# A change to a kernel

A Trainium2 kernel in Tile. Each change is traced through the code before it is run; then its result is given, and at the end why.

## The inputs

From the reference program:

~~~python
D_MODEL = 2048
BATCH = 1
SEQ = 512
DEPTH = 1
HEAD_DIM = 64
MIX_WIDTH = D_MODEL
A_WIDTH = MIX_WIDTH // 4
A_HEADS = A_WIDTH // HEAD_DIM
A_KV_HEADS = 2
CMP_BLOCK = 32
CMP_STRIDE = 16
SEL_BLOCK = 64
SEL_TOPK = 16
SEL_LOCAL = 2
NSA_WINDOW = 512
Q_CHUNK = 128
FORCE_BONUS = 1.0e4
B_WIDTH = MIX_WIDTH // 2
B_HEADS = 4
B_HEAD_DIM = B_WIDTH // B_HEADS
CONV_WIDTH = 4
MLSTM_CHUNK = 64
C_WIDTH = MIX_WIDTH - A_WIDTH - B_WIDTH
C_HEADS = C_WIDTH // HEAD_DIM
C_KV_HEADS = 2
SWA_WINDOW = 128
BAND_BLOCK = 128
NEG_INF = -1.0e30
EPS = 1.0e-6
IN_SPLITS = (
    A_WIDTH,
    A_KV_HEADS * HEAD_DIM,
    A_KV_HEADS * HEAD_DIM,
    A_KV_HEADS * HEAD_DIM,
    A_KV_HEADS * HEAD_DIM,
    A_KV_HEADS * HEAD_DIM,
    A_KV_HEADS * HEAD_DIM,
    A_HEADS * 3,
    A_WIDTH,
    2 * B_WIDTH,
    B_WIDTH,
    B_HEADS,
    B_HEADS,
    B_WIDTH,
    B_WIDTH,
    C_WIDTH,
    C_KV_HEADS * HEAD_DIM,
    C_KV_HEADS * HEAD_DIM,
    C_WIDTH,
)
~~~

The reference program's inputs, by name, type and shape:

~~~text
x: float32 [1, 512, 2048]
norm_g: float32 [1, 2048]
w_in: float32 [1, 2048, 8224]
w_out: float32 [1, 2048, 2048]
cmp_pe_k: float32 [1, 32, 64]
cmp_w1_k: float32 [1, 2048, 64]
cmp_w2_k: float32 [1, 64, 64]
cmp_pe_v: float32 [1, 32, 64]
cmp_w1_v: float32 [1, 2048, 64]
cmp_w2_v: float32 [1, 64, 64]
mlstm_conv_w: float32 [1, 4, 2048]
mlstm_conv_b: float32 [1, 2048]
mlstm_i_bias: float32 [1, 4]
mlstm_f_bias: float32 [1, 4]
mlstm_norm_g: float32 [1, 1024]
swa_sinks: float32 [1, 8]
final_norm_g: float32 [2048]
~~~

## The kernel

This version passes the check below.

~~~python
from contextlib import ExitStack
import numpy as np
import concourse.bass as bass
import concourse.tile as tile
from concourse import mybir
from concourse._compat import with_exitstack
import concourse._compat as _compat
def _warn_once_fixed(msg, *args, **kwargs):
    kwargs.pop("level", None)
    pass
_compat.warn_once_per_call_stack = _warn_once_fixed
_compat.log.warn_once_per_call_stack = _warn_once_fixed
try:
    import concourse.bass as _b
    _b.log.warn_once_per_call_stack = _warn_once_fixed
except Exception:
    pass
F32 = mybir.dt.float32
F32R = mybir.dt.float32r
AF = mybir.ActivationFunctionType
OP = mybir.AluOpType
AX = mybir.AxisListType
T, D, P = 512, 2048, 128
NU = 46
KT = D // P
NT = T // P
EPS = 1e-6
NEG = -1.0e30
C_ID, C_DM, C_CM, C_CP, C_CS, C_VA, C_TR, C_SL, C_N = 0, 128, 640, 896, 1024, 1152, 1156, 1668, 2180
def make_consts():
    c = np.zeros((P, C_N), np.float32)
    p = np.arange(P)[:, None]
    c[:, C_ID:C_DM] = np.eye(P)
    dist = 384 + p - np.arange(512)[None]
    c[:, C_DM:C_CM] = np.where(dist >= 0, -dist, NEG)
    dist = 128 + p - np.arange(256)[None]
    c[:, C_CM:C_CP] = np.where((dist >= 0) & (dist < 128), -dist, NEG)
    t = (np.arange(NT)[None] * P + p)
    i = np.arange(32)
    vis = (i[None, None] * 16 + 31 <= t[:, :, None]) & (i < 31)
    c[:, C_CP:C_CS] = np.where(vis, 0.0, NEG).reshape(P, 128)
    c[:, C_CS:C_VA] = np.where(p <= np.arange(P)[None], 0.0, NEG)
    c[:, C_VA:C_TR] = vis.any(-1)
    c[:, C_TR:C_SL] = p <= np.arange(512)[None]
    for h in range(4):
        c[h, C_SL + h * P:C_SL + (h + 1) * P] = 1.0
    return c
@with_exitstack
def hymba_layer(ctx, tc, x, norm_g, w_in, w_out, pe_k, w1_k, w2_k, pe_v, w1_v, w2_v, conv_w, conv_b,
                i_bias, f_bias, mnorm_g, sinks, final_g, consts, out):
    nc = tc.nc
    PE, ACT, DVE, POOL, SP = nc.tensor, nc.scalar, nc.vector, nc.gpsimd, nc.sync
    cp = ctx.enter_context(tc.tile_pool(name="cp", bufs=1))
    big = ctx.enter_context(tc.tile_pool(name="big", bufs=8))
    ws = ctx.enter_context(tc.tile_pool(name="ws", bufs=3))
    ar = ctx.enter_context(tc.tile_pool(name="ar", bufs=NU))
    sm = ctx.enter_context(tc.tile_pool(name="sm", bufs=4))
    ps = ctx.enter_context(tc.tile_pool(name="ps", bufs=4, space=bass.MemoryType.PSUM))
    ctx.enter_context(tc.manual_schedule())
    def U(name, dt=F32):
        return ar.tile([P, 516], dt, tag="u", name=name)
    def WK(name):
        return ps.tile([P, 512], F32, tag="wk", bufs=4, name=name)
    def ACC(name):
        return ps.tile([P, 512], F32, tag="acc", bufs=4, name=name)
    def S(name, n, bufs=4):
        return sm.tile([P, n], F32, tag=name, bufs=bufs, name=name)
    def f(ap):
        return ap.bitcast(F32)
    epst = cp.tile([P, 1], F32, name="epst")
    DVE.memset(epst, EPS)
    def rsqrt(y, q, n_mean, tag):
        n = q.shape[-1]
        s = S(tag + "s", n, 2)
        v = S(tag + "v", n, 2)
        t = S(tag + "t", n, 2)
        ACT.activation(s, q, AF.Sqrt, scale=1.0 / n_mean, bias=epst)
        DVE.tensor_scalar(v, q, 1.0 / n_mean, EPS, op0=OP.mult, op1=OP.add)
        DVE.reciprocal(y, s)
        DVE.tensor_mul(t, v, y)
        DVE.tensor_mul(t, t, y)
        DVE.tensor_scalar(t, t, -0.5, 1.5, op0=OP.mult, op1=OP.add)
        DVE.tensor_mul(y, y, t)
    def hilo(src, hi, lo, hi_eng=None):
        if hi_eng is DVE:
            DVE.tensor_copy(hi, src)
        else:
            ACT.copy(hi, src)
        DVE.tensor_tensor(lo, src, f(hi), op=OP.subtract)
    RAW, WH, WL = {}, {}, {}
    class Group:
        def __init__(self, name, w, segs, mode, evac, kps=2):
            self.name, self.w, self.segs, self.mode, self.evac, self.kps = name, w, segs, mode, evac, kps
            self.n = sum(b - a for a, b in segs)
    def dma_piece(g, i, eng=None):
        kps = g.kps
        raw = ws.tile([P, kps, g.n], F32, tag="raw", bufs=3, name="raw")
        o = 0
        for a, b in g.segs:
            src = g.w[i * kps * P:(i + 1) * kps * P, a:b]
            SP.dma_start(raw[:, :, o:o + b - a], src.rearrange("(k p) c -> p k c", p=P))
            o += b - a
        RAW[g.name, i] = raw
    def split_piece(g, i):
        raw = RAW.pop((g.name, i))
        per = max(1, 512 // g.n) if g.n <= 256 else 1
        his, los = [], []
        for j in range(0, g.kps, per):
            t = {}
            def hi_(j=j, t=t):
                if g is outs[3] and i * g.kps + j >= KT - TAIL:
                    t["h"] = U("wth", F32R)[:, None, :512]
                    t["l"] = U("wtl", F32R)[:, None, :512]
                else:
                    t["h"] = ws.tile([P, per, g.n], F32R, tag="wh", bufs=6, name="wh")
                    t["l"] = ws.tile([P, per, g.n], F32R, tag="wl", bufs=6, name="wl")
                for q in range(per):
                    k = i * g.kps + j + q
                    if g.mode == "O":
                        ACT.copy(t["h"][:, q], raw[:, j + q])
                    else:
                        ACT.activation(t["h"][:, q], raw[:, j + q], AF.Copy, scale=gcol[:, k:k + 1])
            def lo_(j=j, t=t):
                for q in range(per):
                    k = i * g.kps + j + q
                    if g.mode == "O":
                        DVE.tensor_tensor(t["l"][:, q], raw[:, j + q], f(t["h"][:, q]), op=OP.subtract)
                    else:
                        DVE.scalar_tensor_tensor(t["l"][:, q], raw[:, j + q], gcol[:, k:k + 1], f(t["h"][:, q]),
                                                 op0=OP.mult, op1=OP.subtract)
                    WH[g.name, k] = t["h"][:, q]
                    WL[g.name, k] = t["l"][:, q]
            his.append(hi_)
            los.append(lo_)
        return his, los
    lanes = []
    def step():
        for l in list(lanes):
            try:
                next(l)
            except StopIteration:
                lanes.remove(l)
    def start(gen):
        lanes.append(gen)
        return gen
    def finish(*gens):
        while any(g in lanes for g in gens):
            step()
    ident = cp.tile([P, P], F32, name="ident")
    gcol = cp.tile([P, KT], F32, name="gcol")
    warm = S("warm", 1)
    ACT.activation(warm, epst, AF.Sqrt)
    g0 = Group("g0", w_in[0], [(896, 1024), (1152, 1304), (7584, 7712), (4888, 4896)], "T", None)
    X = {}
    def load_x(t):
        X[t] = [U(f"x{t}_{c}") for c in range(4)]
        for c in range(4):
            SP.dma_start(X[t][c][:, :512], x[0, t * P:(t + 1) * P, c * 512:(c + 1) * 512])
    hTh = [big.tile([P, 4, T], F32R, tag="b4", name=f"hTh{c}") for c in range(4)]
    hTl = [big.tile([P, 4, T], F32R, tag="b4", name=f"hTl{c}") for c in range(4)]
    def HH(k, a=0, b=T):
        return hTh[k // 4][:, k % 4, a:b]
    def HL(k, a=0, b=T):
        return hTl[k // 4][:, k % 4, a:b]
    G0H, G0L, G0R = {}, {}, {}
    def g0_dma(i):
        raw = ws.tile([P, 2, 416], F32, tag="raw", bufs=3, name="raw")
        o = 0
        for a, b in g0.segs:
            src = w_in[0, i * 2 * P:(i + 1) * 2 * P, a:b].rearrange("(k p) c -> p k c", p=P)
            (SP if b - a > 16 else POOL).dma_start(raw[:, :, o:o + b - a], src)
            o += b - a
        G0R[i] = raw
    def g0_split(i):
        raw = G0R.pop(i)
        for j in range(2):
            k = 2 * i + j
            if k < 14:
                hi, lo = U("g0h", F32R), U("g0l", F32R)
            else:
                hi = ws.tile([P, 1, 512], F32R, tag="wh", bufs=6, name="g0h")[:, 0]
                lo = ws.tile([P, 1, 512], F32R, tag="wl", bufs=6, name="g0l")[:, 0]
            ACT.activation(hi[:, :416], raw[:, j], AF.Copy, scale=gcol[:, k:k + 1])
            DVE.scalar_tensor_tensor(lo[:, :416], raw[:, j], gcol[:, k:k + 1], f(hi[:, :416]),
                                     op0=OP.mult, op1=OP.subtract)
            G0H[k], G0L[k] = hi, lo
    def x_norm(t):
        ssq = S("xssq", 4, 2)
        junk = WK("junk")
        for c in range(4):
            xc = X[t][c][:, :512]
            ACT.activation(junk, xc, AF.Square, accum_out=ssq[:, c:c + 1])
        v = S("xq", 1, 2)
        DVE.tensor_reduce(v, ssq, axis=AX.X, op=OP.add)
        r = S("xr", 1, 2)
        rsqrt(r, v, D, "x")
        for c in range(4):
            xc = X[t][c][:, :512]
            if c % 2:
                ACT.activation(xc, xc, AF.Copy, scale=r)
            else:
                DVE.tensor_scalar(xc, xc, r, None, op0=OP.mult)
    def x_transpose(t, c):
        p = WK("xT")
        for b in range(4):
            PE.transpose(p[:, b * P:(b + 1) * P], X[t][c][:, b * P:(b + 1) * P], ident)
        pv = p.rearrange("p (b t) -> p b t", b=4)
        hi = hTh[c][:, :, t * P:(t + 1) * P]
        ACT.copy(hi, pv)
        DVE.tensor_tensor(hTl[c][:, :, t * P:(t + 1) * P], pv, f(hi), op=OP.subtract)
    ngrow = U("ngrow")
    SP.dma_start(ngrow[:KT, :P], norm_g[0].rearrange("(k p) -> k p", p=P))
    POOL.dma_start(ident, consts[:, C_ID:C_DM])
    load_x(0)
    for i in range(3):
        g0_dma(i)
    p = WK("gT")
    PE.transpose(p[:, :KT], ngrow[:KT, :P], ident[:KT, :KT])
    ACT.copy(gcol, p[:, :KT])
    hw = WK("warm")
    for _ in range(20):
        PE.transpose(hw[:, :P], ident, ident)
    x_norm(0)
    g0_split(0)
    g0_dma(3)
    load_x(1)
    VG = {}
    for c in range(4):
        x_transpose(0, c)
    accs = {}
    def g0_mm(t, k):
        if k == 0:
            accs[t] = ACC("acc")
        acc, s = accs[t], (t * P, (t + 1) * P)
        PE.matmul(acc[:, :416], HH(k, *s), G0H[k][:, :416], start=(k == 0), stop=False)
        PE.matmul(acc[:, :416], HH(k, *s), G0L[k][:, :416], start=False, stop=False)
        PE.matmul(acc[:, :416], HL(k, *s), G0H[k][:, :416], start=False, stop=(k == KT - 1))
        if k == KT - 1:
            VG[t] = U(f"vg{t}")
            ACT.copy(VG[t][:, :416], acc[:, :416])
    for k in range(8):
        if k % 2 == 0 and k < 6:
            g0_split(k // 2 + 1)
            if k < 4:
                g0_dma(4 + k // 2)
        if k == 2:
            x_norm(1)
        if k == 6:
            g0_dma(6)
        g0_mm(0, k)
    for c in range(4):
        x_transpose(1, c)
    g0_split(4)
    g0_dma(7)
    for k in range(8):
        if k == 1:
            g0_split(5)
            load_x(2)
        if k == 3:
            g0_split(6)
        if k == 5:
            g0_split(7)
        g0_mm(1, k)
    for t in (0, 1):
        for k in range(8, 16):
            g0_mm(t, k)
            if t == 0 and k == 10:
                x_norm(2)
                load_x(3)
            if t == 1 and k >= 12:
                x_transpose(2, k - 12)
    def g0_rest(early):
        for t in (2, 3):
            for k in range(KT):
                g0_mm(t, k)
                if t == 2 and k == 5:
                    x_norm(3)
                if t == 2 and k >= 12:
                    x_transpose(3, k - 12)
                if t == 3 and k in (3, 8):
                    early(k)
        G0H.clear()
        G0L.clear()
    dmast = cp.tile([P, 512], F32, name="dmast")
    cmast = cp.tile([P, 256], F32, name="cmast")
    cpmask = cp.tile([P, 128], F32, name="cpmask")
    csmask = cp.tile([P, 128], F32, name="csmask")
    visany = cp.tile([P, 4], F32, name="visany")
    sel, tri, prow = U("sel"), U("tri"), U("prow")
    POOL.dma_start(sel[:4, :512], consts[:4, C_SL:C_N])
    POOL.dma_start(tri[:, :512], consts[:, C_TR:C_SL])
    bias8 = cp.tile([P, 8], F32, name="bias8")
    POOL.dma_start(bias8[:, 0:4], i_bias[0:1, :].to_broadcast([P, 4]))
    POOL.dma_start(bias8[:, 4:8], f_bias[0:1, :].to_broadcast([P, 4]))
    POOL.dma_start(prow[0:64, :P], conv_w[0].rearrange("i (c p) -> (i c) p", p=P))
    POOL.dma_start(prow[64:80, :P], conv_b[0].rearrange("(c p) -> c p", p=P))
    POOL.dma_start(prow[80:88, :P], mnorm_g[0].rearrange("(c p) -> c p", p=P))
    POOL.dma_start(prow[88:104, :P], pe_k[0].rearrange("(l a) d -> l (a d)", a=2))
    POOL.dma_start(prow[104:120, :P], pe_v[0].rearrange("(l a) d -> l (a d)", a=2))
    for tl, a, b in ((csmask, C_CS, C_VA), (dmast, C_DM, C_CM), (cmast, C_CM, C_CP), (cpmask, C_CP, C_CS),
                     (visany, C_VA, C_TR)):
        POOL.dma_start(tl, consts[:, a:b])
    sinkb = cp.tile([P, 8], F32, name="sinkb")
    POOL.dma_start(sinkb, sinks[0:1, :].to_broadcast([P, 8]))
    nsink = cp.tile([P, 8], F32, name="nsink")
    pcol = cp.tile([P, 120], F32, name="pcol")
    w2k = cp.tile([64, 128], F32, name="w2k")
    w2v = cp.tile([64, 64], F32, name="w2v")
    for o in (0, 64):
        POOL.dma_start(w2k[:, o:o + 64], w2_k[0])
    POOL.dma_start(w2v, w2_v[0])
    B = {}
    def gates():
        p = WK("pT")
        PE.transpose(p[:, :120], prow[:120, :P], ident[:120, :120])
        ACT.copy(pcol, p[:, :120])
        DVE.tensor_scalar(nsink, sinkb, -1.0, None, op0=OP.mult)
        g = cp.tile([P, 4, 8], F32, name="gif")
        for t in range(4):
            DVE.tensor_add(g[:, t], VG[t][:, 408:416], bias8)
        fp = g[:, :, 4:8]
        def W(name):
            return cp.tile([P, 4, 4], F32, name=name)
        na, e, u, l, um, lf = W("g_na"), W("g_e"), W("g_u"), W("g_l"), W("g_um"), W("g_lf")
        DVE.scalar_tensor_tensor(na, fp, -1.0, fp, op0=OP.mult, op1=OP.max)
        ACT.activation(e, na, AF.Exp, scale=-1.0)
        DVE.tensor_scalar(u, e, 1.0, None, op0=OP.add)
        ACT.activation(l, u, AF.Ln)
        DVE.tensor_scalar(um, u, -1.0, None, op0=OP.add)
        DVE.tensor_tensor(um, e, um, op=OP.subtract)
        DVE.reciprocal(na, u)
        DVE.tensor_mul(um, um, na)
        DVE.tensor_add(l, l, um)
        DVE.tensor_scalar(u, fp, 0.0, None, op0=OP.min)
        DVE.tensor_tensor(lf, u, l, op=OP.subtract)
        for _ in range(5):
            yield
        bp, ip = WK("bp"), WK("ip")
        for i in range(4):
            PE.matmul(bp[:4, i * P:], lf[:, i, :], tri[:, :512 - i * P], start=(i == 0), stop=(i == 3))
        for i in range(4):
            PE.transpose(ip[:4, i * P:(i + 1) * P], g[:, i, 0:4], ident)
        brow, arow, c0, c1 = U("brow"), U("arow"), U("cm0"), U("cm1")
        ACT.copy(brow[:4, :512], bp[:4])
        DVE.tensor_tensor(arow[:4, :512], ip[:4], brow[:4, :512], op=OP.subtract)
        yield
        src, dst = arow, c0
        d = 1
        while d < T:
            DVE.tensor_copy(dst[:4, :d], src[:4, :d])
            DVE.tensor_tensor(dst[:4, d:512], src[:4, d:512], src[:4, :512 - d], op=OP.max)
            src, dst = dst, (c1 if dst is c0 else c0)
            d *= 2
            yield
        negm, emr = U("negm"), U("emr")
        DVE.tensor_scalar(negm[:4, :512], src[:4, :512], 0.0, -1.0, op0=OP.max, op1=OP.mult)
        DVE.tensor_tensor(emr[:4, :512], negm[:4, :512], brow[:4, :512], op=OP.subtract)
        ACT.activation(emr[:4, :512], emr[:4, :512], AF.Exp)
        yield
        p = WK("acp")
        for i in range(4):
            PE.transpose(p[:, 4 * i:4 * i + 4], arow[:4, i * P:(i + 1) * P], ident[:4, :4])
        for i in range(4):
            PE.transpose(p[:, 16 + 4 * i:20 + 4 * i], emr[:4, i * P:(i + 1) * P], ident[:4, :4])
        cols = cp.tile([P, 32], F32, name="gcols")
        ACT.copy(cols, p[:, :32])
        B["a"] = lambda i, h: cols[:, 4 * i + h:4 * i + h + 1]
        B["e"] = lambda i, h: cols[:, 16 + 4 * i + h:17 + 4 * i + h]
        B["negm"] = negm
    def ev_bv(pair):
        B["v", pair] = {}
        def ev(t, acc):
            hi = U("vh", F32R)[:, :516].rearrange("p (h e) -> p h e", h=2)
            lo = U("vl", F32R)[:, :516].rearrange("p (h e) -> p h e", h=2)
            av = acc.rearrange("p (h e) -> p h e", h=2)
            ACT.copy(hi[:, :, :256], av)
            DVE.tensor_tensor(lo[:, :, :256], av, f(hi[:, :, :256]), op=OP.subtract)
            DVE.memset(f(hi[:, :, 256:]), 1.0)
            DVE.memset(f(lo[:, :, 256:]), 0.0)
            B["v", pair][t] = (hi, lo)
        return ev
    def ev_qk(h):
        xs = {}
        def ev(c, acc):
            xs[c] = U("cx")
            ACT.copy(xs[c][:, :512], acc)
            if c == 3:
                B["head", h] = start(head(h, xs))
        return ev
    def head(h, xs):
        qk = {}
        for c in range(4):
            ct = 2 * h + c if c < 2 else 8 + 2 * h + c - 2
            xc, y = xs.pop(c), U("cy")
            ACT.activation(y[:, :512], xc[:, :512], AF.Identity, scale=pcol[:, 48 + ct:49 + ct],
                           bias=pcol[:, 64 + ct:65 + ct])
            yield
            for s in (1, 2, 3):
                w = pcol[:, (3 - s) * 16 + ct:(3 - s) * 16 + ct + 1]
                DVE.scalar_tensor_tensor(y[:, s:512], xc[:, :512 - s], w, y[:, s:512], op0=OP.mult, op1=OP.add)
            ACT.activation(xc[:, :512], y[:, :512], AF.Tanh, scale=0.5)
            yield
            DVE.scalar_tensor_tensor(y[:, :512], xc[:, :512], 1.0, y[:, :512], op0=OP.add, op1=OP.mult)
            hi, lo = U("qkh", F32R), U("qkl", F32R)
            hilo(y[:, :512], hi[:, :512], lo[:, :512])
            qk[c] = (hi, lo)
            yield
        yield
        yield
        mb = WK("mb")
        PE.matmul(mb, sel[:4, h * P:(h + 1) * P], B["negm"][:4, :512], start=True, stop=True)
        yield
        d4, off = U("d4"), [U("off0"), U("off1")]
        offv = [off[0][:, 0:384], off[1][:, 0:256], off[1][:, 256:384], None]
        for i in range(4):
            DVE.scalar_tensor_tensor(d4[:, i * P:(i + 1) * P], mb[:, i * P:(i + 1) * P], B["a"](i, h), csmask,
                                     op0=OP.add, op1=OP.min)
            if i < 3:
                ACT.activation(offv[i], mb[:, (i + 1) * P:], AF.Exp, bias=B["a"](i, h))
        ACT.activation(d4[:, :512], d4[:, :512], AF.Exp)
        yield
        yield
        PH, PL = [], []
        for i in range(4):
            sp = WK("sp")
            n = 512 - i * P
            mm = []
            for c in range(2):
                (qh, ql), (kh, kl) = qk[c], qk[2 + c]
                ks = slice(i * P, (i + 1) * P)
                qs = slice(i * P, 512)
                mm += [(kh[:, ks], qh[:, qs]), (kh[:, ks], ql[:, qs]), (kl[:, ks], qh[:, qs])]
            for j, (a, b) in enumerate(mm):
                PE.matmul(sp[:, :n], a, b, start=(j == 0), stop=(j == 5))
            yield
            pf = U("pf")
            DVE.scalar_tensor_tensor(pf[:, :P], sp[:, :P], 1.0 / 64, d4[:, i * P:(i + 1) * P], op0=OP.mult, op1=OP.mult)
            if i < 3:
                DVE.scalar_tensor_tensor(pf[:, P:n], sp[:, P:n], 1.0 / 64, offv[i], op0=OP.mult, op1=OP.mult)
            hi, lo = U("ph", F32R), U("pl", F32R)
            hilo(pf[:, :n], hi[:, :n], lo[:, :n])
            PH.append(hi)
            PL.append(lo)
            yield
        qk.clear()
        del d4, off, offv
        for t in range(4):
            o = WK("num")
            hs = slice((h % 2) * 256, (h % 2) * 256 + 256)
            for i in range(t + 1):
                b = slice((t - i) * P, (t - i + 1) * P)
                vh, vl = B["v", h // 2][i]
                PE.matmul(o[:, :258], PH[i][:, b], vh[:, h % 2], start=(i == 0), stop=False)
                PE.matmul(o[:, :258], PH[i][:, b], vl[:, h % 2], start=False, stop=False)
                PE.matmul(o[:, :258], PL[i][:, b], vh[:, h % 2], start=False, stop=(i == t))
            yield
            dn = S("dn", 1)
            DVE.tensor_scalar(dn, o[:, 256:257], -1.0, None, op0=OP.mult)
            DVE.tensor_tensor(dn, dn, o[:, 256:257], op=OP.max)
            DVE.tensor_scalar(dn, dn, B["e"](t, h), 2.0, op0=OP.max, op1=OP.mult)
            rec = S("rec", 1)
            DVE.reciprocal(rec, dn)
            if ("hb", h // 2, t) not in B:
                B["hb", h // 2, t] = U("hb")
            ACT.activation(B["hb", h // 2, t][:, hs], o[:, :256], AF.Copy, scale=rec)
            yield
    def ev_bo(pair):
        ssq = S("bssq", 8, 2)
        def ev(t, acc):
            hb = B["hb", pair, t]
            th = U("bth")
            ACT.activation(th[:, :512], acc, AF.Tanh, scale=0.5)
            DVE.scalar_tensor_tensor(hb[:, :512], th[:, :512], 1.0, hb[:, :512], op0=OP.add, op1=OP.mult)
            if t == 3:
                B["hbT", pair] = start(hb_post(pair, ssq))
        return ev
    def hb_post(pair, ssq):
        yield
        for t in range(4):
            hb, th = B["hb", pair, t], U("bsq")
            for q in range(2):
                ACT.activation(th[:, q * 256:(q + 1) * 256], hb[:, q * 256:(q + 1) * 256], AF.Square,
                               accum_out=ssq[:, 2 * t + q:2 * t + q + 1])
            yield
        r = S("br", 8, 2)
        rsqrt(r, ssq, 256, "b")
        DVE.tensor_scalar(r, r, 0.5, None, op0=OP.mult)
        yield
        for t in range(4):
            hb = B["hb", pair, t]
            for q in range(2):
                s = slice(q * 256, (q + 1) * 256)
                DVE.tensor_scalar(hb[:, s], hb[:, s], r[:, 2 * t + q:2 * t + q + 1], None, op0=OP.mult)
            if t % 2:
                yield
        yield
        yield
        for c in range(4):
            p = WK("hbT")
            for t in range(4):
                PE.transpose(p[:, t * P:(t + 1) * P], B["hb", pair, t][:, c * P:(c + 1) * P], ident)
            o = U("hbT")
            ACT.activation(o[:, :512], p, AF.Copy, scale=pcol[:, 80 + 4 * pair + c:81 + 4 * pair + c])
            B["hbTt", pair, c] = o
            yield
        for t in range(4):
            B.pop(("hb", pair, t))
    MIX = {}
    def ev_bz(pair):
        def ev(c, acc):
            th = U("zth")
            ACT.activation(th[:, :512], acc, AF.Tanh, scale=0.5)
            DVE.scalar_tensor_tensor(th[:, :512], th[:, :512], 1.0, acc, op0=OP.add, op1=OP.mult)
            start(bz_post(pair, c, th))
        return ev
    def bz_post(pair, c, th):
        o = B.pop(("hbTt", pair, c))
        DVE.tensor_mul(o[:, :512], o[:, :512], th[:, :512])
        hi, lo = U("mixh", F32R), U("mixl", F32R)
        hilo(o[:, :512], hi[:, :512], lo[:, :512])
        MIX[4 + 4 * pair + c] = (hi, lo)
        return
        yield
    Q2, K2, Z = {}, {}, {}
    def ev_q(nm):
        def ev(c, acc):
            for q in range(2):
                h = 2 * c + q
                t = U("q2", F32R)
                sc = 2.0 ** (h - 2)
                pp = acc[64 * q:64 * q + 64, :]
                ACT.activation(t[0:64, :512], pp, AF.Copy, scale=sc)
                DVE.scalar_tensor_tensor(t[64:128, :512], pp, sc, f(t[0:64, :512]), op0=OP.mult, op1=OP.subtract)
                Q2[nm, h] = t
        return ev
    def ev_z(nm):
        def ev(c, acc):
            th = U("z")
            ACT.activation(th[:, :512], acc, AF.Tanh, scale=0.5)
            DVE.scalar_tensor_tensor(th[:, :512], th[:, :512], 1.0, acc, op0=OP.add, op1=OP.mult)
            Z[nm, c] = th
        return ev
    def k_dup(nm, kf):
        for g in range(2):
            hi, lo = U("k2h", F32R), U("k2l", F32R)
            rows = slice(64 * g, 64 * g + 64)
            for o in (0, 64):
                ACT.copy(hi[o:o + 64, :512], kf[rows, :512])
            for o in (0, 64):
                DVE.tensor_tensor(lo[o:o + 64, :512], kf[rows, :512], f(hi[rows, :512]), op=OP.subtract)
            K2[nm, g] = (hi, lo)
            yield
    KV = {}
    def ev_kv(c, acc):
        t = U("kvf")
        ACT.copy(t[:, :512], acc)
        nm = ("kc", "vc", "ks", "kw")[c]
        KV[nm] = t
        if c >= 2:
            start(k_dup(nm, t))
        if c == 1:
            B["cmp"] = start(compress())
    def ev_ck(c, acc):
        t = U("kvf")
        ACT.copy(t[:, :512], acc)
        start(k_dup("ck", t))
    kch = [cp.tile([P, 32], F32R, name=f"kch{g}") for g in range(2)]
    kcl = [cp.tile([P, 32], F32R, name=f"kcl{g}") for g in range(2)]
    vbd = [cp.tile([P, 256], F32, name=f"vbd{g}") for g in range(2)]
    PCT = {}
    def compress():
        w1t = {}
        for nm, w1 in (("kc", w1_k), ("vc", w1_v)):
            w1t[nm] = [U("w1"), U("w1")]
            for q in range(2):
                SP.dma_start(w1t[nm][q][:, :512].rearrange("p (l j) -> p l j", l=8),
                             w1[0, q * 1024:(q + 1) * 1024].rearrange("(l p) j -> p l j", p=P))
        yield
        h1 = {}
        for nm, po in (("kc", 88), ("vc", 104)):
            kf = KV.pop(nm)
            bk = [U("bk"), U("bk")]
            for q in range(2):
                bv = bk[q][:, :512].rearrange("p (l g i) -> p l g i", l=8, g=2)
                for g in range(2):
                    for par in range(2):
                        src = kf[64 * g:64 * g + 64, :512].rearrange("p (i l) -> p l i", l=16)
                        dst = bv[64 * par:64 * par + 64, :, g, :31]
                        s = src[:, par::2, q:q + 31] if False else src[:, par::2, q:q + 31]
                        (ACT.copy if par else DVE.tensor_copy)(dst, s)
                pe = pcol[:, po + 8 * q:po + 8 * q + 8]
                for g in range(2):
                    DVE.tensor_copy(bv[:, :, g, 31], pe)
                yield
            yield
            yield
            hp = WK("hp")
            for l in range(16):
                PE.matmul(hp[:64, :64], w1t[nm][l // 8][:, (l % 8) * 64:(l % 8) * 64 + 64],
                          bk[l // 8][:, (l % 8) * 64:(l % 8) * 64 + 64], start=(l == 0), stop=(l == 15))
            yield
            ht = U("h1" + nm)
            hs, th, pb = ht[:64, 0:64], ht[:64, 64:128], ht[:64, 128:129]
            ACT.copy(pb, hp[:64, 31:32])
            DVE.tensor_scalar(hs, hp[:64, :64], pb, None, op0=OP.add)
            ACT.activation(th, hs, AF.Tanh, scale=0.5)
            DVE.tensor_scalar(hs, hs, 0.5, None, op0=OP.mult)
            DVE.scalar_tensor_tensor(hs, th, 1.0, hs, op0=OP.add, op1=OP.mult)
            h1[nm] = hs
            yield
        p = WK("kcp")
        PE.matmul(p[:, :64], w2k, h1["kc"], start=True, stop=True)
        for g in range(2):
            rep = U("vrep")[:64, :128].rearrange("p (a i) -> p a i", a=4)
            DVE.tensor_copy(rep, h1["vc"][:, None, 32 * g:32 * g + 32].to_broadcast([64, 4, 32]))
            PE.matmul(p[:, 64 + 64 * g:128 + 64 * g], rep.rearrange("p a b -> p (a b)"), w2v, start=True, stop=True)
        yield
        for g in range(2):
            ACT.copy(kch[g], p[:, 32 * g:32 * g + 32])
            DVE.tensor_tensor(kcl[g], p[:, 32 * g:32 * g + 32], f(kch[g]), op=OP.subtract)
            DVE.memset(vbd[g], 0.0)
            for a in range(4):
                DVE.tensor_copy(vbd[g][32 * a:32 * a + 32, 64 * a:64 * a + 64],
                                p[32 * a:32 * a + 32, 64 + 64 * g:128 + 64 * g])
        yield
    gsig = cp.tile([P, 4, 24], F32, name="gsig")
    def cmp_soft(g):
        sp = WK("csp")
        spv = sp.rearrange("p (h t i) -> p h t i", h=4, t=4)
        for hh in range(4):
            q2 = Q2["a", 4 * g + hh]
            for t in range(4):
                PE.matmul(spv[:, hh, t, :], q2[:, t * P:(t + 1) * P], kch[g], start=True, stop=False)
                PE.matmul(spv[:, hh, t, :], q2[:, t * P:(t + 1) * P], kcl[g], start=False, stop=True)
        yield
        s = U("csc")
        sv = s[:, :512].rearrange("p (h t i) -> p h t i", h=4, t=4)
        DVE.tensor_tensor(sv, spv, cpmask.rearrange("p (t i) -> p t i", t=4)[:, None].to_broadcast([P, 4, 4, 32]),
                          op=OP.add)
        mx = S("cmx", 16, 2)
        s3 = s[:, :512].rearrange("p (a i) -> p a i", i=32)
        DVE.tensor_reduce(mx, s3, axis=AX.X, op=OP.max)
        DVE.tensor_tensor(s3, s3, mx[:, :, None].to_broadcast([P, 16, 32]), op=OP.subtract)
        for hh in range(4):
            ACT.activation(s[:, hh * P:(hh + 1) * P], s[:, hh * P:(hh + 1) * P], AF.Exp,
                           scale=2.0 ** -(4 * g + hh + 1))
        yield
        sm_, w = S("csm", 16, 2), S("cw", 16, 2)
        DVE.tensor_reduce(sm_, s3, axis=AX.X, op=OP.add)
        DVE.reciprocal(sm_, sm_)
        wv = w.rearrange("p (h t) -> p h t", h=4)
        gv = gsig.rearrange("p t (h b) -> p h t b", b=3)[:, 4 * g:4 * g + 4, :, 0]
        DVE.tensor_tensor(wv, gv, visany[:, None, :].to_broadcast([P, 4, 4]), op=OP.mult)
        DVE.tensor_mul(w, w, sm_)
        pc = U("pc")
        DVE.tensor_tensor(pc[:, :512].rearrange("p (t h i) -> p h t i", h=4, t=4),
                          sv, wv[:, :, :, None].to_broadcast([P, 4, 4, 32]), op=OP.mult)
        yield
        yield
        yield
        p = WK("pct")
        for t in range(4):
            PE.transpose(p[:, t * P:(t + 1) * P], pc[:, t * P:(t + 1) * P], ident)
        yield
        o = U("pct")
        ACT.copy(o[:, :512], p)
        PCT[g] = o
    PB = {0: (1, 384), 1: (2, 0), 2: (1, 0), 3: (0, 0)}
    TB = {0: (0, 0), 1: (1, 0), 2: (2, 0), 3: (1, 384)}
    ready, done = {}, {}
    def a_scores():
        while B["cmp"] in lanes:
            yield
        for t in range(4):
            ACT.activation(gsig[:, t], VG[t][:, 256:280], AF.Tanh, scale=0.5)
        DVE.tensor_scalar(gsig, gsig, 0.5, 0.5, op0=OP.mult, op1=OP.add)
        yield
        n = 0
        for pr in range(4):
            if pr % 2 == 0:
                yield from cmp_soft(pr // 2)
            for br, nm in ((1, "ks"), (2, "kw")):
                while n >= 2 and n - 2 not in done:
                    yield
                hs = (2 * pr, 2 * pr + 1)
                pt = {h: [U("pp") for _ in range(3)] for h in hs}
                st = {h: (S("nmx", 4), S("sum", 4)) for h in hs}
                for j in (3, 2, 1, 0):
                    for h in hs:
                        nk = P * (j + 1)
                        kh, kl = K2[nm, h // 4]
                        sp = WK("sc")
                        q2 = Q2["a", h][:, j * P:(j + 1) * P]
                        PE.matmul(sp[:, :nk], q2, kh[:, :nk], start=True, stop=False)
                        PE.matmul(sp[:, :nk], q2, kl[:, :nk], start=False, stop=True)
                        u, o = PB[j]
                        b = pt[h][u][:, o:o + nk]
                        DVE.tensor_tensor_reduce(b, sp[:, :nk], dmast[:, 512 - nk:], scale=-(2.0 ** -(h + 1)),
                                                 scalar=3.0e38, op0=OP.add, op1=OP.min, accum_out=st[h][0][:, j:j + 1])
                        ACT.activation(b, b, AF.Exp, scale=-1.0, bias=st[h][0][:, j:j + 1],
                                       accum_out=st[h][1][:, j:j + 1])
                        yield
                for h in hs:
                    w = S("wgt", 4)
                    DVE.reciprocal(w, st[h][1])
                    DVE.tensor_mul(w, w, gsig[:, :, 3 * h + br])
                    for j in (3, 2, 1, 0):
                        nk = P * (j + 1)
                        u, o = PB[j]
                        b = pt[h][u][:, o:o + nk]
                        DVE.tensor_scalar(b, b, w[:, j:j + 1], None, op0=OP.mult)
                    yield
                ready[n] = pt
                n += 1
    def a_out():
        n = 0
        for pr in range(4):
            hs = (2 * pr, 2 * pr + 1)
            g = pr // 2
            ob = None
            for br, vo in ((1, 0), (2, 128)):
                while n not in ready:
                    yield
                if br == 1:
                    ob = WK("oT")
                    PE.matmul(ob, vbd[g][:, (pr % 2) * 128:(pr % 2) * 128 + 128], PCT[g][:, :512],
                              start=True, stop=False, skip_group_check=True)
                pt = ready.pop(n)
                tt = {h: [None] * 3 for h in hs}
                for u in range(3):
                    for h in hs:
                        p = WK("pT")
                        w = 0
                        for i in ((0,), (1, 3), (2,))[u]:
                            for j in range(i, 4):
                                pu, po = PB[j]
                                PE.transpose(p[:, w:w + P], pt[h][pu][:, po + i * P:po + (i + 1) * P], ident)
                                w += P
                        tt[h][u] = U("ptT")
                        (ACT.copy if h % 2 else DVE.tensor_copy)(tt[h][u][:, :w], p[:, :w])
                        yield
                yield
                for i in range(4):
                    u, o = TB[i]
                    for q, h in enumerate(hs):
                        PE.matmul(ob[64 * q:64 * q + 64, i * P:], VG[i][:, vo + 64 * g:vo + 64 * g + 64],
                                  tt[h][u][:, o:o + 512 - i * P], start=False, stop=(br == 2 and i == 3),
                                  skip_group_check=True)
                    if i in (0, 1):
                        yield
                done[n] = True
                n += 1
                yield
            y_out("a", pr, ob)
    def y_out(nm, pr, ob):
        z = Z.pop((nm, pr))
        DVE.scalar_tensor_tensor(z[:, :512], ob, 0.5, z[:, :512], op0=OP.mult, op1=OP.mult)
        hi, lo = U("mixh", F32R), U("mixl", F32R)
        hilo(z[:, :512], hi[:, :512], lo[:, :512])
        MIX[(0 if nm == "a" else 12) + pr] = (hi, lo)
        for h in (2 * pr, 2 * pr + 1):
            Q2.pop((nm, h))
    cready, cdone = {}, {}
    def c_scores():
        for pr in range(4):
            while pr >= 2 and pr - 2 not in cdone:
                yield
            hs = (2 * pr, 2 * pr + 1)
            g = pr // 2
            pt = {h: [U("cpp") for _ in range(2)] for h in hs}
            st = {h: (S("nmx", 4), S("sum", 4)) for h in hs}
            kh, kl = K2["ck", g]
            for jj in range(2):
                for h in hs:
                    sp = WK("csc")
                    for j in (2 * jj, 2 * jj + 1):
                        nk = 128 if j == 0 else 256
                        o = 256 * (j % 2) + 256 - nk
                        ks = slice((j + 1) * P - nk, (j + 1) * P)
                        q2 = Q2["c", h][:, j * P:(j + 1) * P]
                        PE.matmul(sp[:, o:o + nk], q2, kh[:, ks], start=True, stop=False)
                        PE.matmul(sp[:, o:o + nk], q2, kl[:, ks], start=False, stop=True)
                    for j in (2 * jj, 2 * jj + 1):
                        nk = 128 if j == 0 else 256
                        o = 256 * (j % 2) + 256 - nk
                        b = pt[h][jj][:, o:o + nk]
                        DVE.tensor_tensor_reduce(b, sp[:, o:o + nk], cmast[:, 256 - nk:], scale=-(2.0 ** -(h + 1)),
                                                 scalar=nsink[:, h:h + 1], op0=OP.add, op1=OP.min,
                                                 accum_out=st[h][0][:, j:j + 1])
                        ACT.activation(b, b, AF.Exp, scale=-1.0, bias=st[h][0][:, j:j + 1],
                                       accum_out=st[h][1][:, j:j + 1])
                    yield
            yield
            for h in hs:
                es, w = S("es", 4), S("wgt", 4)
                ACT.activation(es, st[h][0], AF.Exp, bias=sinkb[:, h:h + 1])
                DVE.tensor_add(w, st[h][1], es)
                DVE.reciprocal(w, w)
                for j in range(4):
                    nk = 128 if j == 0 else 256
                    o = 256 * (j % 2) + 256 - nk
                    b = pt[h][j // 2][:, o:o + nk]
                    DVE.tensor_scalar(b, b, w[:, j:j + 1], None, op0=OP.mult)
                yield
            cready[pr] = pt
    def c_out():
        blocks = [(0, 0), (1, 0), (1, 1), (2, 1), (2, 2), (3, 2), (3, 3)]
        for pr in range(4):
            while pr not in cready:
                yield
            hs = (2 * pr, 2 * pr + 1)
            g = pr // 2
            pt = cready.pop(pr)
            tt = {h: [None, None] for h in hs}
            for u in range(2):
                for h in hs:
                    p = WK("cpT")
                    bl = blocks[4 * u:4 * u + 4]
                    for n, (j, i) in enumerate(bl):
                        o = 256 * (j % 2) + 128 * (i - j + 1)
                        PE.transpose(p[:, n * P:(n + 1) * P], pt[h][j // 2][:, o:o + P], ident)
                    tt[h][u] = U("cptT")
                    w = len(bl) * P
                    (ACT.copy if h % 2 else DVE.tensor_copy)(tt[h][u][:, :w], p[:, :w])
                    yield
            yield
            yield
            ob = WK("coT")
            for n, (j, i) in enumerate(blocks):
                for q, h in enumerate(hs):
                    PE.matmul(ob[64 * q:64 * q + 64, j * P:(j + 1) * P], VG[i][:, 280 + 64 * g:344 + 64 * g],
                              tt[h][n // 4][:, (n % 4) * P:(n % 4 + 1) * P], start=(i < j or j == 0), stop=(i == j),
                              skip_group_check=True)
            cdone[pr] = True
            yield
            y_out("c", pr, ob)
    w0 = w_in[0]
    def qk_segs(h):
        return [(1816 + 256 * h, 2072 + 256 * h), (2840 + 256 * h, 3096 + 256 * h)]
    groups = [
        Group("bv0", w0, [(3864, 4376)], "T", ev_bv(0)),
        Group("qk0", w0, qk_segs(0), "F", ev_qk(0)),
        Group("qk1", w0, qk_segs(1), "F", ev_qk(1)),
        Group("bv1", w0, [(4376, 4888)], "T", ev_bv(1)),
        Group("qk2", w0, qk_segs(2), "F", ev_qk(2)),
        Group("qk3", w0, qk_segs(3), "F", ev_qk(3)),
        Group("kv", w0, [(512, 896), (1024, 1152)], "F", ev_kv),
        Group("az", w0, [(1304, 1816)], "F", ev_z("a")),
        Group("aq", w0, [(0, 512)], "F", ev_q("a")),
        Group("bo0", w0, [(4896, 5408)], "T", ev_bo(0)),
        Group("bo1", w0, [(5408, 5920)], "T", ev_bo(1)),
        Group("cz", w0, [(7712, 8224)], "F", ev_z("c")),
        Group("cq", w0, [(6944, 7456)], "F", ev_q("c")),
        Group("ck", w0, [(7456, 7584)], "F", ev_ck, kps=4),
        Group("bz0", w0, [(5920, 6432)], "F", ev_bz(0)),
        Group("bz1", w0, [(6432, 6944)], "F", ev_bz(1)),
    ]
    by = {g.name: g for g in groups}
    Y, XR = {}, {}
    yssq = cp.tile([P, 16], F32, name="yssq")
    def ev_out(n):
        def ev(t, acc):
            y = Y[t][:, n]
            DVE.tensor_tensor(y, acc, XR[n][:, t], op=OP.add)
            junk = U("yj")
            ACT.activation(junk[:, :512], y, AF.Square, accum_out=yssq[:, 4 * t + n:4 * t + n + 1])
            DVE.tensor_mul(y, y, FG[:, n])
            if n == 3:
                v = S("yq", 1, 2)
                DVE.tensor_reduce(v, yssq[:, 4 * t:4 * t + 4], axis=AX.X, op=OP.add)
                r = S("yr", 1, 2)
                rsqrt(r, v, D, "y")
                for c in range(4):
                    if c % 2:
                        ACT.activation(Y[t][:, c], Y[t][:, c], AF.Copy, scale=r)
                    else:
                        DVE.tensor_scalar(Y[t][:, c], Y[t][:, c], r, None, op0=OP.mult)
                    SP.dma_start(out[0, t * P:(t + 1) * P, c * 512:(c + 1) * 512], Y[t][:, c])
        return ev
    outs = [Group(f"out{n}", w_out[0], [(n * 512, n * 512 + 512)], "O", ev_out(n)) for n in range(4)]
    TAIL = 8
    def lhs(g, k, c):
        wh, wl = WH[g.name, k], WL[g.name, k]
        if g.mode == "F":
            s = slice(c * P, (c + 1) * P)
            return [(wh[:, s], HH(k)), (wh[:, s], HL(k)), (wl[:, s], HH(k))]
        if g.mode == "T":
            h, l = HH(k, c * P, (c + 1) * P), HL(k, c * P, (c + 1) * P)
        else:
            mh, ml = MIX[k]
            h, l = mh[:, c * P:(c + 1) * P], ml[:, c * P:(c + 1) * P]
        return [(h, wh), (h, wl), (l, wh)]
    pieces = [(g, i) for g in groups + outs for i in range(KT // g.kps)]
    def early(k):
        if k == 3:
            for i in range(3):
                dma_piece(*pieces[i])
        else:
            for i in range(2):
                his, los = split_piece(*pieces[i])
                for fn in his + los:
                    fn()
                dma_piece(*pieces[3 + i])
    g0_rest(early)
    start(gates())
    first = {("bo0"): (a_scores, a_out), ("bz0"): (c_scores, c_out)}
    FG = None
    def mms(g, k, c):
        n = T if g.mode == "F" else g.n
        for q, (a, b) in enumerate(lhs(g, k, c)):
            PE.matmul(accs[c][:, :n], a, b, start=(k == 0 and q == 0), stop=(k == KT - 1 and q == 2))
    def todo_split(pos):
        if pos >= len(pieces):
            return []
        his, los = split_piece(*pieces[pos])
        return his + los
    for pos, (g, i) in enumerate(pieces):
        np_ = KT // g.kps
        nct = g.n // P if g.mode == "F" else NT
        if i == 0:
            if g.name in first:
                for fn in first[g.name]:
                    B[fn.__name__] = start(fn())
            if g.name == "out0":
                hTh.clear()
                hTl.clear()
                FG = big.tile([P, 4, 512], F32, tag="b4", name="fg")
                POOL.dma_start(FG, final_g.rearrange("(o c n) -> o c n", o=1, c=4).to_broadcast([P, 4, 512]))
                for t in range(4):
                    Y[t] = big.tile([P, 4, 512], F32, tag="b4", name="y")
            if g.mode == "O":
                n = int(g.name[3])
                XR[n] = big.tile([P, 4, 512], F32, tag="b4", name="xr")
                POOL.dma_start(XR[n], x[0, :, n * 512:(n + 1) * 512].rearrange("(t p) c -> p t c", p=P))
        todo = []
        if g is outs[3] and i >= np_ - TAIL // g.kps:
            if i == np_ - 1:
                for c in range(nct):
                    for k in range(KT - TAIL, KT):
                        mms(g, k, c)
                    g.evac(c, accs[c])
            else:
                for fn in todo_split(pos + 2):
                    fn()
                if pos + 5 < len(pieces):
                    dma_piece(*pieces[pos + 5])
            continue
        if pos + 2 < len(pieces):
            his, los = split_piece(*pieces[pos + 2])
            his, los = his + [None], [None] + los
            todo = [(a, b) for a, b in zip(his, los)]
        ks = range(i * g.kps, (i + 1) * g.kps)
        if g.mode == "O":
            while any(k not in MIX for k in ks):
                step()
        for c in range(nct):
            for fn in (todo.pop(0) if todo else ()):
                if fn:
                    fn()
            if i == 0:
                accs[c] = ACC("acc")
            for k in ks:
                mms(g, k, c)
            if i == np_ - 1:
                g.evac(c, accs[c])
            step()
        for fns in todo:
            for fn in fns:
                if fn:
                    fn()
        if pos + 5 < len(pieces):
            dma_piece(*pieces[pos + 5])
_INS = ['x', 'norm_g', 'w_in', 'w_out', 'cmp_pe_k', 'cmp_w1_k', 'cmp_w2_k', 'cmp_pe_v', 'cmp_w1_v', 'cmp_w2_v',
        'mlstm_conv_w', 'mlstm_conv_b', 'mlstm_i_bias', 'mlstm_f_bias', 'mlstm_norm_g', 'swa_sinks', 'final_norm_g']
def kernel(**inputs):
    import numpy as _np
    import concourse.bacc as _bacc
    import concourse.tile as _tile
    from concourse import mybir as _mybir
    from concourse.bass_utils import run_bass_kernel_spmd as _run
    nc = _bacc.Bacc("TRN2", target_bir_lowering=False, num_devices=1)
    arrays, args = {}, []
    for name in _INS + ["consts"]:
        a = make_consts() if name == "consts" else _np.ascontiguousarray(inputs[name])
        arrays[f"in_{name}_dram"] = a
        args.append(nc.dram_tensor(f"in_{name}_dram", a.shape, _mybir.dt.from_np(a.dtype), kind="ExternalInput").ap())
    args.append(nc.dram_tensor("out_0_dram", (1, T, D), _mybir.dt.float32, kind="ExternalOutput").ap())
    with _tile.TileContext(nc) as tc:
        hymba_layer(tc, *args)
    r = _run(nc, [arrays], core_ids=[0])
    return r.results[0]["out_0_dram"]
~~~

## The check

Each version is built for the chip and then run in the instruction-level simulator with its race detector on. The run must end, and the outputs must be finite and agree with the reference within bounds. A version can fail by a data race, a semaphore race, a deadlock, NaN or inf, wrong values, a read of memory that it has not written, or a refusal by the build. The simulator fills memory that was never written with NaN and refuses most reads of bytes that still belong to an earlier tile. Tile gives a tile its slot at its first write; tiles of one tag take their slots in the order in which the code first writes them, while other ready work may be reordered; a deadlock over slots is found when the kernel is built.

## Change 1, to the kernel above

~~~diff
--- before.py
+++ after.py
@@ -21,7 +21,7 @@
 OP = mybir.AluOpType
 AX = mybir.AxisListType
 T, D, P = 512, 2048, 128
-NU = 46
+NU = 42
 KT = D // P
 NT = T // P
 EPS = 1e-6
~~~

### Trace

1. The diff has one hunk: `NU = 46` becomes `NU = 42`. `NU` is read only at `ar = ctx.enter_context(tc.tile_pool(name="ar", bufs=NU))`. The sole tag of that pool is "u", `[P, 516]` at 4 bytes, 2064 bytes per tile. Four slots go. No PSUM bank, shape, index or explicit semaphore changes.

2. Space: SBUF use falls by about 8 KiB per partition, so no space refusal can follow. Closed.

3. Does the g0 phase fit? `if k < 14` puts 14 pairs in "u", 28 tiles. At `load_x(3)`, X[2] and X[3] add 8, giving 36. `VG[0]` makes 37; `VG[1]` comes only after `x_transpose(2, 2)`. `x_transpose(2, ...)` then reads X[2] for the last time, and `sel, tri, prow` bring 28+2+4+3 = 37. This fits in 42.

4. Do the mLSTM heads fit? Take head 3 after its `mb` matmul, the last read of `sel` and `negm`. VG 4, the pair-1 `vh`/`vl` 8 and `hb` 8 make 20. At i=2 the head holds qk 8, `d4`, `off1`, three `ph`/`pl` pairs (6) and `pf`: 17. The sum is 37. Head 1 at the third `bv1` evacuation: VG 4, V pair 0 8, V pair 1 6, `hb` 4, `sel`, `negm`, PH/PL 8, total 32. Both fit.

5. What is held when `bo0` starts `a_scores` and `a_out`?
   - VG: 4, read by `a_out` and later by `c_out`.
   - `hb`: 8, two pairs by four t, first released by `hb_post` after the `bo0` evacuation.
   - K2 for "ks" and "kw": 2 names × 2 groups × (hi, lo) = 8.
   - Q2 "a": 8 heads.
   - Z "a": 4, held until `y_out`.

   That is 32. `compress` and `k_dup` have ended during `az`. `cmp_soft(0)` leaves `PCT[0]`, read by the `ob` matmul of pr 0 and again of pr 1, so 33.

6. How do the lanes advance? Each c trip calls `step()`, so `bo0` has 8 × 4 = 32 steps. `a_scores` yields once after gsig and six times in `cmp_soft`, so n=0 scores run at steps 8 to 15 and weights at 16 and 17. At step 18 it sets `ready[0]` and begins n=1; its guard is `while n >= 2 and n - 2 not in done`, which does not hold n=1 back. `a_out` stands after it in `lanes` and takes n=0 in the same step.

7. Slots by hand from step 18. The n=0 `pp` tiles are 3 × 2 = 6, so 39.
   - Step 18: n=1 h0 j=3 writes a `pp`, 40. `a_out` u=0, first head, writes `ptT`, 41. The `ob` matmul reads `PCT[0]`, which stays live for pr 1.
   - Step 19: n=1 h1 j=3, 42. `a_out` u=0, second head, needs a `ptT`: the 43rd.

   Is any n=0 `pp` free by then? u=0 transposes column block i=0; u=1 still reads the j=1 tile (`PB[1]` is tile 2), and u=2 reads tiles 0 and 1. None is finished. Q2 of the first pair is still read by n=1 through step 25.

8. Step 21, with releases counted: 33 base, n=0 with 4 `pp` and 4 `ptT`, n=1 with 4 `pp`: 45. At step 22 the fifth n=1 `pp` is written before the u=2 transposes: 33+8+5 = 46. The old constant equals this peak, which agrees with the passing code.

9. Could a wait resolve it, since PE may run ahead? The first candidate release is `pp[h0][2]` after step 20's transposes. "wk" has four slots: `ob`, step 19's `p`, step 20's `sp` and `p`. These transposes can issue, so one slot might appear for the 43rd tile. The 44th, step 20's `pp`, is then needed by the DVE `tensor_tensor_reduce` that alone reads `sp`. The next release is step 21's transposes, after step 21's `sc` matmul. With `ob`, step 20's `sp` and `p`, and step 21's `sp` filling "wk", step 21's `p` has no slot. `sp` waits for the DVE write, which waits for a "u" slot, which waits for those transposes. The cycle closes even on this generous reading; `tc.manual_schedule()` keeps the DVE's instructions in the order written, so nothing behind steps past.

10. Later places (`bo0` evacuation's `bth`, `c_scores`, `wth`/`wtl`) lie behind this point. Values and operands are untouched.

11. Ranking: slot exhaustion in `bo0` around steps 19 to 21 is met on every schedule, since code order fixes it: 43 to 46 live tiles against 42 slots. No race or wrong value comes before it. The forecast is a deadlock over "u" slots, found by the build.

Verdict before the run: it deadlocks (chance of passing: 5 in 100).

### Result

The version deadlocked.

~~~text
DeadlockException: Deadlock detected!
Tile fg_7754 (needed by I-7755, InstDMACopy from kernel.py::928) is waiting for a slot of tag 'b4' of pool 'big' (bufs=8); all of that tag's slots are held by hTh0_81, hTh1_82, hTh2_83, hTh3_84, hTl0_85, hTl1_86, hTl2_87, hTl3_88.
Tile raw_4701 (needed by I-4702, InstDMACopy from kernel.py::101) is waiting for a slot of tag 'raw' (without tag= or offset=, a tile's tag is its name) of pool 'ws' (bufs=3); all of that tag's slots are held by raw_4485, raw_4541, raw_4630.
Tile pp_4570 (needed by I-4621, InstCustomDveAnt from kernel.py::698) is waiting for a slot of tag 'u' of pool 'ar' (bufs=42); all of that tag's slots are held by hb_1753, hb_1781, hb_1824, hb_1862, hb_2992, hb_3020, hb_3064, hb_3102, k2h_3567, k2h_3594, k2h_3600, k2h_3618, k2l_3568, k2l_3595, k2l_3601, k2l_3619, pct_4414, pp_4416, pp_4417, pp_4419, pp_4420, pp_4421, pp_4569, pp_4572, ptT_4591, ptT_4610, q2_4235, q2_4238, q2_4251, q2_4254, q2_4264, q2_4267, q2_4276, q2_4279, vg0_451, vg1_498, vg2_642, vg3_726, z_3947, z_3960, z_3970, z_3979.
Tile pT_4646 (needed by I-4647, InstMatmult from kernel.py::737) is waiting for a slot of tag 'wk' of pool 'ps' (bufs=4); all of that tag's slots are held by oT_4584, pT_4623, sc_4618, sc_4641.
If the tiles on a line above must be live at the same time, raise bufs= for their tag or give some of them another tag.
  line 988, in kernel: with _tile.TileContext(nc) as tc:
~~~

## Trying a fix

Steps 7 to 9 found it: `pp_4570` waits for tag 'u', whose 42 holders are step 5's 33 plus seven `pp` and two `ptT`; `sc_4618` and `sc_4641` sit in 'wk', where `pT_4646` waits. A repair must keep n=1 and n=2 scores from overlapping the previous output.

~~~diff
--- before.py
+++ after.py
@@ -681,5 +681,6 @@
                 yield from cmp_soft(pr // 2)
             for br, nm in ((1, "ks"), (2, "kw")):
-                while n >= 2 and n - 2 not in done:
+                lag = 1 if n < 3 else 2
+                while n >= lag and n - lag not in done:
                     yield
                 hs = (2 * pr, 2 * pr + 1)
~~~

Without overlap the first pass peaks at 33 + 8 = 41. From n=3 overlap returns: 29 held plus 13 gives exactly 42, also with `bth`, and again at n=6 once the four `cz` tiles exist. `a_out` ends about 20 steps later, near step 124, still before the `cq` evacuations at 125, and the c phase stays near 41. The main risk is a miscount by one, since two places have no spare slot. Chance of passing: 85 in 100.

The patched version passed the check.

The patched version passes, in the simulator and not on a chip. This confirms that the later start cures the shortage with `NU = 42` kept; it does not measure the hand-counted peaks. The cause's "must" is too strong: by the code-order count, n=1 could start five steps into the previous output and stay at 42. The patch waits for all of it, giving up that overlap for n=1 and n=2. The code shows no other place to mend.

## Why change 1 failed

Tile gives each "u" tile its slot at its first write, in code order, as "The check" says. A stalled lane therefore cannot be passed by a later tile of that tag. Before the change the two-deep guard of `a_scores` was safe because `NU = 46` gave every tile a slot at the peak of the code-order count, 33 + 4 + 4 + 5 = 46.

On a chip. The build stops while the instructions are being ordered, so no program exists and nothing reaches a chip.

The trace in hindsight. The forecast was right, by the right cause. Step 9 decided it: it named the four "wk" holders and the tile left without a slot, and the message prints them. Step 5's base of 33 recounts from the held list, and step 8's 45 and 46 recount from the code. The result settles step 9's doubt whether PE running ahead frees enough: it frees one tile. The patched version's pass agrees with step 6, which found that the guard does not hold n=1 back: holding it back, with n=2, lets the smaller pool pass.

To carry over. When `bufs` of a tag shared by several generator lanes is cut, count the live tiles step by step where two lanes hand tiles over, and follow the first missing slot through the other pools it blocks. Here the `ready` hand-over to `a_out` counts up to 46 live "u" tiles in code order, and with 42 slots the four of "wk" let PE run ahead far enough to free only one.
